# A change to a kernel

A Trainium2 kernel in Tile. Each change is traced through the code before it is run; then its result is given, and at the end why.

## The inputs

From the reference program:

~~~python
D_MODEL = 2048
BATCH = 1
SEQ = 512
DEPTH = 1
HEAD_DIM = 128
ATTN_WIDTH = D_MODEL // 2
ATTN_HEADS = ATTN_WIDTH // HEAD_DIM
POOL_WIDTH = D_MODEL // 2
POOL_WINDOWS = (2, 4, 8, 16)
POOL_GROUPS = len(POOL_WINDOWS)
POOL_GROUP_WIDTH = POOL_WIDTH // POOL_GROUPS
DILATED_PATTERNS = ((128, 1), (512, 4), (2048, 16))
SUB_BLOCK = 128
D_FF = 4 * D_MODEL
ROPE_THETA = 10000.0
LN_EPS = 1e-5
DEEPNORM_ALPHA = (2.0 * DEPTH) ** 0.25
DEEPNORM_BETA = (8.0 * DEPTH) ** -0.25
IN_SPLITS = (ATTN_WIDTH, 2 * ATTN_WIDTH, 3 * ATTN_WIDTH, 3 * ATTN_WIDTH + POOL_WIDTH,
             3 * ATTN_WIDTH + POOL_WIDTH + D_MODEL)
IN_WIDTH = 3 * ATTN_WIDTH + POOL_WIDTH + 2 * D_MODEL
kernel_name = "dilated_attn_pool_gated_hybrid_deepnorm"
_drawn_inputs = setup_inputs
def setup_inputs(seed: int = 0) -> dict:
    key = jax.random.key(seed)
    ks = jax.random.split(key, 20)
    f32 = jnp.float32
    def nrm(k, shape, fan_in, gain=1.0):
        return jax.random.normal(k, shape, f32) * (gain * fan_in ** -0.5)
    x = jax.random.normal(ks[0], (BATCH, SEQ, D_MODEL), f32)
    positions = (jnp.arange(SEQ, dtype=jnp.int32)[None, :]
                 + jax.random.randint(ks[1], (BATCH, 1), 0, 1024, dtype=jnp.int32))
    w_in = jnp.concatenate([
        nrm(ks[2], (DEPTH, D_MODEL, 2 * ATTN_WIDTH), D_MODEL),
        nrm(ks[3], (DEPTH, D_MODEL, ATTN_WIDTH), D_MODEL, DEEPNORM_BETA),
        nrm(ks[4], (DEPTH, D_MODEL, POOL_WIDTH), D_MODEL),
        nrm(ks[5], (DEPTH, D_MODEL, 2 * D_MODEL), D_MODEL),
    ], axis=-1)
    w_pool = nrm(ks[6], (DEPTH, POOL_GROUPS, POOL_GROUP_WIDTH, POOL_GROUP_WIDTH), POOL_GROUP_WIDTH)
    pool_scale = 1.0 + 0.1 * jax.random.normal(ks[7], (DEPTH, POOL_WIDTH), f32)
    w_branch_attn = nrm(ks[8], (DEPTH, ATTN_WIDTH, D_MODEL), ATTN_WIDTH, DEEPNORM_BETA)
    w_branch_pool = nrm(ks[9], (DEPTH, POOL_WIDTH, D_MODEL), POOL_WIDTH, DEEPNORM_BETA)
    w_out = nrm(ks[10], (DEPTH, D_MODEL, D_MODEL), D_MODEL, DEEPNORM_BETA)
    ln_mix_g = 1.0 + 0.05 * jax.random.normal(ks[11], (DEPTH, D_MODEL), f32)
    ln_mix_b = 0.02 * jax.random.normal(ks[12], (DEPTH, D_MODEL), f32)
    w_ff1 = nrm(ks[13], (DEPTH, D_MODEL, D_FF), D_MODEL, DEEPNORM_BETA)
    w_ff2 = nrm(ks[14], (DEPTH, D_FF, D_MODEL), D_FF, DEEPNORM_BETA)
    ln_ff_g = 1.0 + 0.05 * jax.random.normal(ks[15], (DEPTH, D_MODEL), f32)
    ln_ff_b = 0.02 * jax.random.normal(ks[16], (DEPTH, D_MODEL), f32)
    return {"x": x, "positions": positions, "w_in": w_in, "w_pool": w_pool,
            "pool_scale": pool_scale, "w_branch_attn": w_branch_attn,
            "w_branch_pool": w_branch_pool, "w_out": w_out, "ln_mix_g": ln_mix_g,
            "ln_mix_b": ln_mix_b, "w_ff1": w_ff1, "w_ff2": w_ff2,
            "ln_ff_g": ln_ff_g, "ln_ff_b": ln_ff_b}
def setup_inputs(seed=0):
    import zlib
    import numpy as np
    out = dict(_drawn_inputs(seed))
    spreads = {}
    factors = {'pool_scale': 4.09, 'w_branch_attn': 3.165, 'ln_mix_b': 2.89, 'ln_ff_b': 2.902}
    for name, (base, spread) in spreads.items():
        noise = np.random.default_rng([zlib.crc32(name.encode()), seed]).standard_normal(out[name].shape)
        drawn = base * np.exp(spread * noise) if base else spread * noise
        out[name] = __import__('jax').numpy.asarray(drawn.astype(out[name].dtype))
    for name, factor in factors.items():
        out[name] = (out[name] * factor).astype(out[name].dtype)
    return out
~~~

## The kernel

This version passes the check below.

~~~python
from contextlib import ExitStack
import numpy as np
import concourse.bass as bass
import concourse.tile as tile
from concourse import mybir
from concourse._compat import with_exitstack
F32 = mybir.dt.float32
F32R = mybir.dt.float32r
I32 = mybir.dt.int32
AF = mybir.ActivationFunctionType
OP = mybir.AluOpType
PSUM = bass.MemoryType.PSUM
P = 128
S = 512
DM = 2048
HD = 128
NH = 8
AW = 1024
PW = 1024
DFF = 8192
WINDOWS = (2, 4, 8, 16)
PATTERNS = ((128, 1), (512, 4), (2048, 16))
THETA = 10000.0
EPS = 1e-5
ALPHA = 2.0 ** 0.25
SCALE = HD ** -0.5
NEG = -3.0e38
TWO_PI = 2.0 * np.pi
KK = 2
C_MADD, C_CNT, C_ID, C_RC, C_IF, C_W = 0, 512, 1024, 1152, 1216, 1217
def shape_constants():
    c = np.zeros((P, C_W), np.float32)
    q = np.arange(P)[:, None]
    for blk in range(4):
        dist = P * (3 - blk) + q - np.arange(P)[None, :]
        cnt = np.zeros((P, P), np.float32)
        for window, dilation in PATTERNS:
            cnt += (dist >= 0) & (dist % dilation == 0) & (dist <= window)
        c[:, C_CNT + blk * P:C_CNT + (blk + 1) * P] = cnt
        c[:, C_MADD + blk * P:C_MADD + (blk + 1) * P] = np.where(cnt > 0, 0.0, NEG)
    c[:, C_ID:C_ID + P] = np.eye(P)
    for g, w in enumerate(WINDOWS):
        c[:, C_RC + 16 * g:C_RC + 16 * g + 16] = 1.0 / np.minimum(np.arange(1, 17), w)
    half = HD // 2
    f = np.float64(THETA) ** (-np.arange(half, dtype=np.float64) / half)
    c[:, C_IF] = np.concatenate([f, f])
    return c
class Group:
    def __init__(self, w, nk, mode, act, evac, toks=(0, 4), side=()):
        self.w, self.nk, self.mode, self.act, self.evac = w, nk, mode, act, evac
        self.toks, self.side = toks, list(side)
        self.before = None
        self.ps = None
        self.order = (0, 1, 2, 3)
@with_exitstack
def decoder_layer(ctx: ExitStack, tc: tile.TileContext, x, positions, w_in, w_pool, pool_scale,
                  w_branch_attn, w_branch_pool, w_out, ln_mix_g, ln_mix_b, w_ff1, w_ff2,
                  ln_ff_g, ln_ff_b, consts, vectors, out, h_parts, h_rest, y_parts):
    nc = tc.nc
    G = ctx.enter_context(tc.tile_pool(name="G", bufs=1))
    PSs = ctx.enter_context(ExitStack())
    PS = PSs.enter_context(tc.tile_pool(name="PS", bufs=1, space=PSUM))
    ctx.enter_context(tc.manual_schedule())
    cst = G.tile([P, C_W], F32, name="cst")
    vec = G.tile([P, 40], F32, name="vec")
    psc, gcol, bcol = vec[:, :8], vec[:, 8:24], vec[:, 24:40]
    nh = G.tile([P, 1], F32, name="nh")
    stats = G.tile([P, 4, 4, 6], F32, name="stats")
    mv = G.tile([P, 4, 4], F32, name="mv")
    ident = cst[:, C_ID:C_ID + P]
    def split(dst_h, dst_l, src):
        nc.scalar.activation(dst_h, src, AF.Copy)
        nc.vector.tensor_tensor(dst_l, src, dst_h.bitcast(F32), op=OP.subtract)
    def act_tiles():
        return ([G.tile([P, 4, S], F32R, name="aH", bufs=4) for _ in range(4)],
                [G.tile([P, 4, S], F32R, name="aL", bufs=4) for _ in range(4)])
    groups, steps = [], []
    def add(*a, **k):
        g = Group(*a, **k)
        groups.append(g)
        return g
    raw, hi, lo = {}, {}, {}
    def load(i):
        if not isinstance(steps[i], tuple):
            return steps[i].load()
        g, k0 = steps[i]
        raw[i] = G.tile([P, KK, 512], F32, name="wr", bufs=3)
        nc.sync.dma_start(raw[i], g.w[k0 * P:(k0 + KK) * P, :].rearrange("(k p) n -> p k n", p=P))
    def split_w(i):
        if not isinstance(steps[i], tuple):
            return steps[i].split()
        hi[i] = G.tile([P, KK, 512], F32R, name="wh", bufs=3)
        lo[i] = G.tile([P, KK, 512], F32R, name="wl", bufs=3)
        split(hi[i], lo[i], raw.pop(i))
    def mult(i, mid):
        g, k0 = steps[i]
        t0, t1 = g.toks
        wh, wl = hi.pop(i), lo.pop(i)
        nb = 4 if g.mode == "ws" else t1 - t0
        if k0 == 0 and (g.mode == "ts" or t0 == 0):
            g.ps = [PS.tile([P, 512], F32, name="mm", bufs=6) for _ in range(nb)]
        for b in range(nb):
            if b == nb // 2:
                mid()
            for k in range(KK):
                ah, al = g.act(k0 + k)
                first, last = k0 + k == 0, k0 + k == g.nk - 1
                if g.mode == "ws":
                    c = slice(b * P, (b + 1) * P)
                    t = slice(t0 * P, t1 * P)
                    o = g.ps[b][:, t]
                    pairs = ((wh[:, k, c], ah[:, t]), (wh[:, k, c], al[:, t]), (wl[:, k, c], ah[:, t]))
                else:
                    t = slice((t0 + b) * P, (t0 + b + 1) * P)
                    o = g.ps[b]
                    pairs = ((ah[:, t], wh[:, k, :]), (ah[:, t], wl[:, k, :]), (al[:, t], wh[:, k, :]))
                for j, (l, r) in enumerate(pairs):
                    nc.tensor.matmul(o, l, r, start=first and j == 0, stop=last and j == 2)
    pos = [0, 0, 0]
    late = []
    def more():
        fill(pos[1] - 2)
    def fill(i):
        while pos[1] < min(i + 3, len(steps)):
            if pos[0] == pos[1]:
                load(pos[0])
                pos[0] += 1
            split_w(pos[1])
            pos[1] += 1
            while pos[0] < min(pos[1] + 3, len(steps)):
                load(pos[0])
                pos[0] += 1
    def emit(gs):
        for g in gs:
            n = g.nk // KK
            side = list(g.side)
            if g.before is not None:
                g.before()
            for s in range(n):
                i = pos[2]
                fill(i)
                take = -(-len(side) // (n - s))
                now, side = side[:take], side[take:]
                def mid():
                    if late:
                        late.pop(0)()
                    for f in now:
                        (f[0] if isinstance(f, tuple) else f)()
                mult(i, mid)
                pos[2] += 1
                if s == n - 1:
                    for b in g.order[:len(g.ps)]:
                        g.evac(b, g.ps[b])
                for f in now:
                    if isinstance(f, tuple):
                        f[1]()
    def cols(w, n0):
        return w[:, n0:n0 + 512]
    L1s = ExitStack()
    L1 = L1s.enter_context(tc.tile_pool(name="L1", bufs=1))
    xs = []
    for c in range(4):
        xs.append(L1.tile([P, 4, 512], F32, name="xs", tag=f"mg{c}"))
    xv = x.rearrange("(t p) d -> p t d", p=P)
    xH, xL = act_tiles()
    def x_load(c, q):
        nc.sync.dma_start(xs[c][:, :, q * 256:(q + 1) * 256], xv[:, :, c * 512 + q * 256:c * 512 + (q + 1) * 256])
    def x_t(k):
        p = PS.tile([P, S], F32, name="tp", bufs=1) if k % 2 else PS.tile([P, S], F32, name="sc", bufs=1)
        for t in range(4):
            nc.tensor.transpose(p[:, t * P:(t + 1) * P], xs[k // 4][:, t, (k % 4) * P:(k % 4 + 1) * P], ident)
        split(xH[k // 4][:, k % 4, :], xL[k // 4][:, k % 4, :], p)
    def xact(k):
        return xH[k // 4][:, k % 4, :], xL[k // 4][:, k % 4, :]
    ypH = [None] * 8
    ypL = [None] * 8
    mg = [None] * 4
    qT, kT, oH, oL = [None] * NH, [None] * NH, [None] * NH, [None] * NH
    vt = {}
    uu = {}
    def u_evac(n):
        def f(b, p):
            if b % 2 == 0:
                uu[2 * n + b // 2] = TA[0].tile([P, 2, S], F32, name="uu", bufs=2)
            nc.scalar.activation(uu[2 * n + b // 2][:, b % 2, :], p, AF.Copy)
        return f
    wp = {}
    def wpool_load():
        wp["r"] = L1.tile([P, 4, 2, 256], F32, name="wpr", tag="mg0")
        wp["h"] = L1.tile([P, 4, 2, 256], F32R, name="wph", tag="mg1")
        wp["l"] = L1.tile([P, 4, 2, 256], F32R, name="wpl", tag="mg2")
        for g in range(4):
            nc.sync.dma_start(wp["r"][:, g], w_pool[g].rearrange("(k p) d -> p k d", p=P))
    def wpool_split():
        split(wp["h"], wp["l"], wp["r"])
    pooled = {}
    def pool_sum(g):
        u = uu[g]
        s, m = u, 1
        while m < WINDOWS[g]:
            d = TA[0].tile([P, 2, S], F32, name="ss", bufs=2)
            nc.vector.tensor_copy(d[:, :, :m], s[:, :, :m])
            nc.vector.tensor_add(d[:, :, m:], s[:, :, m:], s[:, :, :S - m])
            s, m = d, 2 * m
        pooled[g] = s
    def pool_diff(g):
        s, u = pooled[g], uu.pop(g)
        d = s
        rc = cst[:, C_RC + 16 * g:C_RC + 16 * g + 16]
        for b in range(2):
            nc.vector.tensor_mul(d[:, b, :16], s[:, b, :16], rc)
        nc.vector.tensor_sub(d[:, :, :16], d[:, :, :16], u[:, :, :16])
        nc.vector.scalar_tensor_tensor(d[:, :, 16:], s[:, :, 16:], 1.0 / WINDOWS[g], u[:, :, 16:],
                                       op0=OP.mult, op1=OP.subtract)
        hl = L1.tile([P, 2, 2, S], F32R, name="phl", tag="mg3")
        split(hl[:, 0], hl[:, 1], d)
        pooled[g] = (hl[:, 0], hl[:, 1])
    def pool_map(g):
        h, l = pooled.pop(g)
        for b in range(2):
            p = PS.tile([P, S], F32, name="tp" if b else "sc", bufs=1)
            for k in range(2):
                c = slice(b * P, (b + 1) * P)
                for j, (a, r) in enumerate(((wp["h"], h), (wp["h"], l), (wp["l"], h))):
                    nc.tensor.matmul(p, a[:, g, k, c], r[:, k, :], start=k == 0 and j == 0,
                                     stop=k == 1 and j == 2)
            e = 2 * g + b
            ypH[e] = L1.tile([P, S], F32R, name="ypH", tag=f"q{e}")
            ypL[e] = L1.tile([P, S], F32R, name="ypL", tag=f"k{e}")
            nc.scalar.activation(ypH[e], p, AF.Copy, scale=psc[:, e:e + 1])
            nc.vector.scalar_tensor_tensor(ypL[e], p, psc[:, e:e + 1], ypH[e].bitcast(F32),
                                           op0=OP.mult, op1=OP.subtract)
    def yp_evac(n):
        def f(b, p):
            if b == 0:
                mg[n] = L1.tile([P, 4, S], F32, name="mg", tag=f"mg{n}")
            nc.scalar.activation(mg[n][:, b, :], p, AF.Copy)
        return f
    rope = {}
    def rope_tables():
        pi = TB[0].tile([P, S], I32, name="pi")
        nc.sync.dma_start(pi, bass.AP(tensor=positions.tensor, offset=positions.offset, ap=[[0, P], [1, S]]))
        ang = TB[0].tile([P, S], F32, name="ang")
        nc.vector.tensor_copy(ang, pi)
        nc.vector.tensor_scalar(ang, ang, cst[:, C_IF:C_IF + 1], None, op0=OP.mult)
        n = TB[0].tile([P, S], F32, name="n")
        magic = 12582912.0
        nc.vector.tensor_scalar(n, ang, 1.0 / TWO_PI, magic, op0=OP.mult, op1=OP.add)
        nc.vector.tensor_scalar(n, n, magic, None, op0=OP.subtract)
        c1 = 6.28125
        c2 = float(np.float32(np.floor((TWO_PI - c1) * 2.0 ** 21) / 2.0 ** 21))
        c3 = TWO_PI - c1 - c2
        for c in (c1, c2, c3):
            nc.vector.scalar_tensor_tensor(ang, n, -c, ang, op0=OP.mult, op1=OP.add)
        nc.vector.tensor_scalar(ang, ang, 3.1415925, -3.1415925, op0=OP.min, op1=OP.max)
        sn = TB[0].tile([P, S], F32, name="sn")
        cs = TB[0].tile([P, S], F32, name="cs")
        nc.scalar.activation(n, ang, AF.Abs)
        nc.scalar.activation(sn, ang, AF.Sin)
        hp = TB[0].tile([P, 1], F32, name="hp")
        nc.vector.memset(hp, float(np.pi / 2))
        nc.scalar.activation(cs, n, AF.Sin, bias=hp, scale=-1.0)
        nc.vector.tensor_scalar(sn[64:], sn[64:], -1.0, None, op0=OP.mult)
        rope["s"], rope["c"] = sn, cs
    def qk_evac(dst, n, letter):
        def f(b, p):
            h = 4 * n + b
            dst[h] = L1.tile([P, S], F32, name=letter + "T", tag=f"{letter}{h}")
            a = TB[0].tile([P, S], F32, name="ra", bufs=2)
            r = TB[0].tile([P, S], F32, name="rb", bufs=2)
            nc.vector.tensor_mul(r[:64], p[64:], rope["s"][64:])
            nc.vector.tensor_mul(r[64:], p[:64], rope["s"][:64])
            nc.vector.tensor_mul(a, p, rope["c"])
            nc.vector.tensor_add(dst[h], a, r)
        return f
    def v_evac(n):
        def f(b, p):
            if not vt:
                vt["v"] = L1.tile([P, 4, AW], F32, name="v")
            nc.scalar.activation(vt["v"][:, b, n * 512:(n + 1) * 512], p, AF.Copy)
        return f
    sm, pT, st = {}, {}, {}
    def s1a(i):
        h, qb = divmod(i, 4)
        n = (qb + 1) * P
        p = PS.tile([P, S], F32, name="sc", bufs=1)
        nc.tensor.matmul(p[:, :n], qT[h][:, qb * P:(qb + 1) * P], kT[h][:, :n], start=True, stop=True)
        sm[i] = TC[0].tile([P, S], F32, name="sm", bufs=4)
        st[i] = TC[0].tile([P, 4], F32, name="st", bufs=4)
        o = C_MADD + (3 - qb) * P
        nc.vector.tensor_add(sm[i][:, :n], p[:, :n], cst[:, o:o + n])
        nc.vector.reduce_max(st[i][:, 0:1], sm[i][:, :n], axis=mybir.AxisListType.X)
        nc.vector.tensor_scalar(st[i][:, 1:2], st[i][:, 0:1], -SCALE, None, op0=OP.mult)
        nc.scalar.activation(sm[i][:, :n], sm[i][:, :n], AF.Exp, bias=st[i][:, 1:2], scale=SCALE)
    def s1b(i):
        h, qb = divmod(i, 4)
        n = (qb + 1) * P
        o = C_CNT + (3 - qb) * P
        nc.vector.scalar_tensor_tensor(sm[i][:, :n], sm[i][:, :n], 1.0, cst[:, o:o + n], op0=OP.mult,
                                       op1=OP.mult, accum_out=st[i][:, 2:3])
        nc.vector.reciprocal(st[i][:, 3:4], st[i][:, 2:3])
        nc.scalar.activation(sm[i][:, :n], sm[i][:, :n], AF.Copy, scale=st[i][:, 3:4])
    def s2(i):
        h, qb = divmod(i, 4)
        if qb == 0:
            pT[h] = TC[0].tile([P, 4, S], F32, name="pT")
        p = PS.tile([P, S], F32, name="tp", bufs=1)
        for k in range(qb + 1):
            nc.tensor.transpose(p[:, k * P:(k + 1) * P], sm[i][:, k * P:(k + 1) * P], ident)
        nc.vector.tensor_copy(pT[h][:, :qb + 1, qb * P:(qb + 1) * P],
                              p[:, :(qb + 1) * P].rearrange("p (k q) -> p k q", q=P))
        sm.pop(i)
    def s3(h):
        p = PS.tile([P, S], F32, name="tp", bufs=1)
        for k in range(4):
            nc.tensor.matmul(p[:, k * P:], vt["v"][:, k, h * HD:(h + 1) * HD], pT[h][:, k, k * P:],
                             start=k == 0, stop=k == 3)
        oH[h] = L1.tile([P, S], F32R, name="oH", tag=f"q{h}")
        oL[h] = L1.tile([P, S], F32R, name="oL", tag=f"k{h}")
        split(oH[h], oL[h], p)
    def attention(s):
        def mid():
            if 0 <= s - 1 < 32:
                s1b(s - 1)
            if 0 <= s - 3 < 32:
                s2(s - 3)
            if s < 32:
                s1a(s)
        def end():
            if 0 <= s - 3 < 32 and (s - 3) % 4 == 3:
                s3((s - 3) // 4)
        return mid, end
    def gp_evac(n):
        def f(b, p):
            g = TC[0].tile([P, S], F32, name="sg", bufs=2)
            nc.scalar.activation(g, p, AF.Sigmoid)
            nc.vector.tensor_mul(mg[n][:, b, :], mg[n][:, b, :], g)
        return f
    sA = {}
    def ga_evac(n):
        def f(b, p):
            if b == 0:
                sA[n] = TC[0].tile([P, 4, S], F32, name="sA", tag="pT", bufs=1)
            nc.scalar.activation(sA[n][:, b, :], p, AF.Sigmoid)
        return f
    mH, mL = [None] * 4, [None] * 4
    def ba_evac(n):
        def f(b, p):
            nc.vector.tensor_mul(sA[n][:, b, :], sA[n][:, b, :], p)
            nc.vector.tensor_add(mg[n][:, b, :], mg[n][:, b, :], sA[n][:, b, :])
        return f
    def m_split(n):
        def f():
            mH[n] = G.tile([P, 4, S], F32R, name="aH", bufs=4)
            mL[n] = G.tile([P, 4, S], F32R, name="aL", bufs=4)
            for b in range(4):
                split(mH[n][:, b, :], mL[n][:, b, :], mg[n][:, b, :])
        return f
    L2 = {}
    acc = []
    yv = x.rearrange("(t p) d -> p t d", p=P)
    def o_evac(n, t0):
        def f(b, p):
            t = t0 + b
            a = acc[t][:, n * 512:(n + 1) * 512]
            nc.vector.scalar_tensor_tensor(a, a, ALPHA, p, op0=OP.mult, op1=OP.add)
            nc.vector.bn_stats(stats[:, t, n, :], a)
        return f
    def ln_stat(t):
        nc.vector.bn_aggr(mv[:, t, 0:2], stats[:, t])
        nc.vector.tensor_scalar(mv[:, t, 2:3], mv[:, t, 1:2], EPS, None, op0=OP.add)
        nc.gpsimd.tensor_tensor(mv[:, t, 3:4], mv[:, t, 2:3], nh, op=OP.pow)
    yH, yL = mH, mL
    def ln1_norm(t0):
        for t in (t0, t0 + 1):
            ln_stat(t)
        for t in (t0, t0 + 1):
            nc.vector.tensor_scalar(acc[t], acc[t], mv[:, t, 0:1], mv[:, t, 3:4],
                                    op0=OP.subtract, op1=OP.mult)
    def ln1_t(t0, j):
        p = PS.tile([P, 2, 2 * P], F32, name="sc" if j % 2 else "tp", bufs=1)
        y = L2["p"].tile([P, 2, 2 * P], F32, name="rl", bufs=2)
        for e in range(2):
            k = 2 * j + e
            for t in range(2):
                nc.tensor.transpose(p[:, e, t * P:(t + 1) * P], acc[t0 + t][:, k * P:(k + 1) * P], ident)
        for e in range(2):
            k = 2 * j + e
            nc.scalar.activation(y[:, e], p[:, e], AF.Identity, bias=bcol[:, k:k + 1], scale=gcol[:, k:k + 1])
        c = slice(2 * j % 4, 2 * j % 4 + 2)
        t = slice(t0 * P, (t0 + 2) * P)
        split(yH[j // 2][:, c, t], yL[j // 2][:, c, t], y)
    def ln1_side(t0):
        return [lambda: ln1_norm(t0)] + [lambda j=j: ln1_t(t0, j) for j in range(8)]
    def ln1_finish(t, op, v):
        nc.vector.tensor_tensor(acc[t], acc[t], L2[v], op=op)
    def y_save(t):
        if t < 2:
            for n in (1, 3):
                c = slice(n * 512, (n + 1) * 512)
                nc.vector.tensor_tensor(acc[t + 2][:, c], acc[t + 2][:, c], acc[t][:, c], op=OP.subtract)
        nc.gpsimd.dma_start(y_parts[t], acc[t])
    def yact(k):
        return yH[k // 4][:, k % 4, :], yL[k // 4][:, k % 4, :]
    def ff1_evac(g):
        R = {}
        def parts(j):
            tags = ("h4", "h5", "h6") if j == 0 or g == 15 else ("h1", "h2", "h3")
            r = R.pop(j)
            for d, a, b, op in ((4, 0, 2, OP.add), (5, 4, 1, OP.subtract), (6, 1, 0, OP.subtract), (7, 3, 5, OP.subtract)):
                nc.vector.tensor_tensor(r[:, d], r[:, a], r[:, b], op=op)
            h = L2["p"].tile([P, 8, 256], F32R, name="hpH", tag=tags[1])
            l = L2["p"].tile([P, 8, 256], F32R, name="hpL", tag=tags[2])
            s = 0 if g >= 14 else 1
            split(h[:, s:], l[:, s:], r[:, s:])
            q = 2 * (g % 2) + j
            for e, v in enumerate((h, l)):
                nc.gpsimd.dma_start(h_parts[g // 2, e, :, :, q].rearrange("s p f -> p s f"), v[:, 1:].bitcast(F32))
                if g >= 14:
                    nc.gpsimd.dma_start(h_rest[e, :, q], v[:, 0].bitcast(F32))
        r4, todo = [], []
        def f(b, p):
            if g < 15:
                r = L2["p"].tile([P, S], F32, name="rl", bufs=2)
            else:
                if not r4:
                    r4.append(L2["p"].tile([P, 4, S], F32, name="r4", tag="w4"))
                r = r4[0][:, b]
            nc.scalar.activation(r, p, AF.Relu)
            if g == 15:
                todo.append((b, r))
                if len(todo) == 4:
                    for b, r in todo:
                        rest_of(b, r)
            else:
                rest_of(b, r)
        def rest_of(b, r):
            j = b % 2
            if b < 2:
                R[j] = L2["p"].tile([P, 8, 256], F32, name="hpR", tag="h4" if j == 0 or g == 15 else "h1")
            nc.scalar.activation(R[j][:, 2 * (b // 2):2 * (b // 2) + 2], r, AF.Square)
            if b >= 2:
                if g == 15:
                    parts(j)
                else:
                    late.append(lambda: parts(j))
        return f
    MO = (("11", 1), ("21", 3), ("22", 7), ("11", 4), ("E", 6), ("22", 5), ("21", 2))
    first_tags = {"11": "w0", "21": "w1", "22": "w2", "12": "w3", "E": "w4"}
    hop, part, PS2 = {}, {}, [None]
    seeded = {1: (2, 0), 2: (2, 512), 6: (0, 0), 3: (0, 512)}
    def h_load(c, m):
        v = L2["p"].tile([P, 2, 4, 256], F32R, name="hop", tag=f"h{m}")
        for e in range(2):
            nc.gpsimd.dma_start(v[:, e], h_parts[c, e, MO[m][1] - 1])
        hop[m] = v
    def w_rows(c, k):
        return w_ff2[c * 1024:(c + 1) * 1024].rearrange("(a k b p) n -> k p a b n", a=2, k=2, b=2)[k]
    class Unit:
        def __init__(self, c, u):
            self.c, self.u, self.b, self.tag, self.next = c, u, {}, {}, None
        def get(self, role):
            self.b[role] = L2["p"].tile([P, 4, 512], F32, name="w2", tag=self.tag[role])
            if role != "E":
                k, n = int(role[0]) - 1, int(role[1]) - 1
                c0 = self.u * 1024 + n * 512
                for a in range(2):
                    nc.sync.dma_start(self.b[role][:, 2 * a:2 * a + 2], w_rows(self.c, k)[:, a, :, c0:c0 + 512])
        def give(self, role, new):
            if self.next is None:
                spare.append(self.tag[role])
            else:
                self.next.tag[new] = self.tag[role]
                if new != "E":
                    self.next.get(new)
    class Piece:
        def __init__(self, unit, j):
            self.u, self.j = unit, j
        def load(self):
            pass
        def split(self):
            u, j = self.u, self.j
            b = u.b
            m, half = divmod(j, 2)
            self.h = G.tile([P, KK, 512], F32R, name="wh", bufs=3)
            self.l = G.tile([P, KK, 512], F32R, name="wl", bufs=3)
            split(self.h, self.l, b[MO[m][0]][:, 2 * half:2 * half + 2])
            tt = nc.vector.tensor_tensor
            if j == 3:
                tt(b["11"], b["12"], b["11"], op=OP.subtract)
            elif j == 5:
                u.get("E")
                tt(b["E"], b["22"], b["12"], op=OP.subtract)
                u.give("12", "11")
            elif j == 7:
                tt(b["22"], b["22"], b["11"], op=OP.subtract)
                u.give("11", "21")
            elif j == 9:
                tt(b["21"], b["21"], b["22"], op=OP.subtract)
                u.give("E", "22")
            elif j == 11:
                u.give("22", "12")
            elif j == 13:
                u.give("21", "E")
        def mult(self):
            u, (m, half) = self.u, divmod(self.j, 2)
            if half == 0:
                u.ps = PS2[0].tile([P, 2, 512], F32, name="pp", bufs=4)
            a = hop[m]
            for t in range(2):
                for k in range(KK):
                    q = 2 * half + k
                    s = slice(t * P, (t + 1) * P)
                    ah, al = a[:, 0, q, s], a[:, 1, q, s]
                    for j, (l, r) in enumerate(((ah, self.h[:, k]), (ah, self.l[:, k]), (al, self.h[:, k]))):
                        nc.tensor.matmul(u.ps[:, t], l, r, start=q + j == 0, stop=q == 3 and j == 2)
            if half:
                p = part[u.u, m]
                if u.c == 0 and m not in seeded:
                    nc.scalar.activation(p, u.ps, AF.Copy)
                else:
                    nc.vector.tensor_tensor(p, p, u.ps, op=OP.add)
                if u.u == 1:
                    h_load(u.c + 1, m)
                elif u.c == 7 and m in (2, 3, 4):
                    tail_load(m)
    spare, kept, rest, rows = [], [], {}, {}
    def bcast(v):
        return bass.AP(tensor=v.tensor, offset=v.offset, ap=[[0, P], [1, DM]])
    def tail_load(m):
        if m == 2:
            rest["h"] = L2["p"].tile([P, 2, 4, 256], F32R, name="hop", tag="h2")
            for e in range(2):
                nc.gpsimd.dma_start(rest["h"][:, e], h_rest[e])
        else:
            rest[m] = L2["p"].tile([P, DM], F32, name="ln", tag=f"h{m}")
            nc.gpsimd.dma_start(rest[m], bcast(ln_ff_g if m == 3 else ln_ff_b))
    class Last:
        def __init__(self, j):
            self.j = j
        def load(self):
            n, k, a = self.j // 4, self.j // 2 % 2, self.j % 2
            self.r = G.tile([P, KK, 512], F32, name="wr", bufs=3)
            nc.sync.dma_start(self.r, w_rows(7, k)[:, a, :, (2 + n) * 512:(3 + n) * 512])
        def split(self):
            if self.j < 3:
                h = G.tile([P, KK, 512], F32R, name="wh", bufs=3)
                l = G.tile([P, KK, 512], F32R, name="wl", bufs=3)
            else:
                v = L2["p"].tile([P, 2, KK, 512], F32R, name="wk", tag=spare.pop(0))
                h, l = v[:, 0], v[:, 1]
            split(h, l, self.r)
            kept.append((h, l))
    def combine(u):
        def f(m, a, b):
            return lambda: nc.vector.tensor_tensor(part[u, m], part[u, a], part[u, b], op=OP.add)
        return [f(5, 0, 5), f(4, 5, 4), f(2, 2, 5), f(2, 2, 3), f(6, 6, 4), f(3, 3, 4), f(1, 1, 0)]
    def block(t, n):
        return rows[n // 2, t // 2][:, t % 2, n % 2]
    ov = out.rearrange("(t p) d -> p t d", p=P)
    def ln_out(t):
        ln_stat(t)
        for u in range(2):
            a, c = rows[u, t // 2][:, t % 2], slice(u * 1024, (u + 1) * 1024)
            g, b = (rest[m][:, c].rearrange("p (n c) -> p n c", n=2) for m in (3, 4))
            nc.vector.scalar_tensor_tensor(a, a, mv[:, t, 0:1], g, op0=OP.subtract, op1=OP.mult)
            nc.vector.scalar_tensor_tensor(a, a, mv[:, t, 3:4], b, op0=OP.mult, op1=OP.add)
            nc.sync.dma_start(ov[:, t, c], a.rearrange("p n c -> p (n c)"))
    OFF = {"q": 0, "k": AW, "v": 2 * AW, "u": 3 * AW, "ga": 3 * AW + PW, "gp": 3 * AW + PW + DM}
    def win(name, n):
        return cols(w_in, OFF[name] + n * 512)
    U = [add(win("u", n), 16, "ws", xact, u_evac(n)) for n in range(2)]
    V = [add(win("v", n), 16, "ts", xact, v_evac(n)) for n in range(2)]
    Bp = [add(cols(w_branch_pool, n * 512), 8, "ws", lambda k: (ypH[k], ypL[k]), yp_evac(n)) for n in range(4)]
    Q = [add(win("q", n), 16, "ws", xact, qk_evac(qT, n, "q")) for n in range(2)]
    K = [add(win("k", n), 16, "ws", xact, qk_evac(kT, n, "k")) for n in range(2)]
    GP = [add(win("gp", n), 16, "ws", xact, gp_evac(n)) for n in range(4)]
    GB = []
    for n in range(4):
        GB.append(add(win("ga", n), 16, "ws", xact, ga_evac(n)))
        GB.append(add(cols(w_branch_attn, n * 512), 8, "ws", lambda k: (oH[k], oL[k]), ba_evac(n)))
    mact = lambda k: (mH[k // 4][:, k % 4, :], mL[k // 4][:, k % 4, :])
    O = [add(cols(w_out, n * 512), 16, "ts", mact, o_evac(n, 0)) for n in range(3)]
    O += [add(cols(w_out, 1536), 16, "ts", mact, o_evac(3, t0), toks=(t0, t0 + 2)) for t0 in (0, 2)]
    F = [add(cols(w_ff1, 0), 16, "ws", yact, lambda b, p: None, toks=(0, 2)),
         add(cols(w_ff1, 0), 16, "ws", yact, ff1_evac(0), toks=(2, 4))]
    F += [add(cols(w_ff1, n * 512), 16, "ws", yact, ff1_evac(n)) for n in range(1, 16)]
    for g in F:
        g.order = (0, 2, 1, 3)
    units = [Unit(c, u) for c in range(8) for u in range(2)][:-1]
    for a, b in zip(units, units[1:]):
        a.next = b
    units[0].tag = dict(first_tags)
    pieces = [Piece(u, j) for u in units for j in range(14)]
    for g in groups:
        for k in range(0, g.nk, KK):
            steps.append((g, k))
    steps += pieces + [Last(j) for j in range(8)]
    TA, TB, TC = [None], [None], [None]
    nc.scalar.dma_start(cst[:, C_ID:C_ID + P], consts[:, C_ID:C_ID + P])
    for c, q, w in ((0, 0, 0), (0, 1, 1), (1, 0, 2), (1, 1, None), (2, 0, None), (2, 1, None), (3, 0, None), (3, 1, None)):
        x_load(c, q)
        if w is not None:
            load(w)
    pos[0] = 3
    nc.scalar.dma_start(vec, vectors)
    nc.scalar.dma_start(cst[:, C_ID + P:], consts[:, C_ID + P:])
    nc.scalar.dma_start(cst[:, :C_ID], consts[:, :C_ID])
    nc.vector.memset(nh, -0.5)
    warm = L1.tile([P, 512], mybir.dt.bfloat16, name="warm", tag="q0")
    nc.vector.memset(warm, 0.0)
    p = PS.tile([P, 512], F32, name="mm", bufs=6)
    for i in range(8):
        nc.tensor.matmul(p, warm[:, :P], warm, start=True, stop=True)
    x_t(0)
    x_t(1)
    U[0].side = [lambda k=k: x_t(k) for k in range(2, 16)] + [wpool_load]
    with tc.tile_pool(name="TA", bufs=1) as TA[0]:
        U[1].side = [wpool_split]
        for g in range(4):
            (U[1], V[0])[g // 2].side += [lambda g=g: pool_sum(g), lambda g=g: pool_diff(g), lambda g=g: pool_map(g)]
        emit(U)
        emit(V)
        emit(Bp[:1])
    with tc.tile_pool(name="TB", bufs=1) as TB[0]:
        Bp[2].side = [rope_tables]
        emit(Bp[1:])
        emit(Q + K)
    with tc.tile_pool(name="TC", bufs=1) as TC[0]:
        at = [attention(s) for s in range(36)]
        for n in range(4):
            GP[n].side = at[8 * n:8 * n + 8]
        GB[0].side = at[32:]
        emit(GP)
        for n in range(4):
            if n == 3:
                GB[7].side = [m_split(0), m_split(1), m_split(2)]
            emit(GB[2 * n:2 * n + 2])
        m_split(3)()
    L1s.close()
    L2s = ctx.enter_context(ExitStack())
    L2["p"] = L2s.enter_context(tc.tile_pool(name="L2", bufs=1))
    for t in range(4):
        acc.append(L2["p"].tile([P, DM], F32, name="acc", tag=f"w{t}"))
        nc.scalar.dma_start(acc[t], yv[:, t])
    L2["g"] = L2["p"].tile([P, DM], F32, name="ln", tag="h0")
    L2["b"] = L2["p"].tile([P, DM], F32, name="ln", tag="w4")
    for v, w in (("g", ln_mix_g), ("b", ln_mix_b)):
        nc.scalar.dma_start(L2[v], bcast(w))
    l0, l2 = ln1_side(0), ln1_side(2)
    nop = lambda: None
    O[4].side = [l0[0], nop] + l0[1:7]
    F[0].side = [(l2[0], l0[7]), l0[8]] + l2[1:7]
    F[1].side = [l2[7], l2[8]] + [nop] * 6
    F[2].side = [lambda v=v: nc.scalar.activation(L2[v], L2[v], AF.Copy, scale=ALPHA) for v in "gb"]
    for t in range(4):
        F[2].side.append(lambda t=t: ln1_finish(t, OP.mult, "g"))
        F[3].side.append(lambda t=t: ln1_finish(t, OP.add, "b"))
    F[4].side = [lambda t=t: y_save(t) for t in range(4)]
    F[15].side = [lambda r=r: units[0].get(r) for r in ("11", "21", "22", "12")] + [lambda: h_load(0, 0)]
    F[16].side = [nop] * 4 + [lambda m=m: h_load(0, m) for m in (1, 2, 3)]
    emit(O)
    emit(F[:1])
    F[1].ps = F[0].ps
    emit(F[1:])
    PSs.close()
    PS2[0] = ctx.enter_context(tc.tile_pool(name="PS2", bufs=1, space=PSUM))
    for m in (4, 5, 6):
        h_load(0, m)
    tiles = [G.tile([P, 2, 2, 512], F32, name="part", tag="aH" if i < 4 else "aL", bufs=4) for i in range(7)]
    for u in range(2):
        for i, (a, b) in enumerate(((1, 2), (6, 3))):
            part[u, a], part[u, b] = tiles[2 * u + i][:, :, 0], tiles[2 * u + i][:, :, 1]
            rows[u, 1 - i] = tiles[2 * u + i]
        part[u, 0], part[u, 4], part[u, 5] = tiles[4 + u][:, 0], tiles[4 + u][:, 1], tiles[6][:, u]
        for m, (t, c) in seeded.items():
            c += u * 1024
            nc.sync.dma_start(part[u, m], y_parts[t:t + 2, :, c:c + 512].rearrange("t p c -> p t c"))
    for p in pieces:
        fill(pos[2])
        if late:
            late.pop(0)()
        p.mult()
        pos[2] += 1
        if p.j == 13 and (p.u.c, p.u.u) == (6, 1):
            late.extend(combine(1))
    late.extend(combine(0))
    for n in range(2):
        for t in range(4):
            late.append(lambda t=t, n=n: nc.vector.bn_stats(stats[:, t, n, :], block(t, n)))
    for t in range(4):
        ps = PS2[0].tile([P, 2, 512], F32, name="pp", bufs=4)
        s = slice(t % 2 * P, (t % 2 + 1) * P)
        for j in range(8):
            if t == 0:
                more()
            n, k, a = j // 4, j // 2 % 2, j % 2
            op = (rest["h"], hop[6], hop[0], hop[1])[2 * (t // 2) + k]
            h, l = kept[j]
            for e in range(KK):
                ah, al = op[:, 0, 2 * a + e, s], op[:, 1, 2 * a + e, s]
                for i, (x0, w0) in enumerate(((ah, h[:, e]), (ah, l[:, e]), (al, h[:, e]))):
                    nc.tensor.matmul(ps[:, n], x0, w0, start=j % 4 + e + i == 0, stop=j % 4 == 3 and e == 1 and i == 2)
        while late:
            late.pop(0)()
        v = rows[1, t // 2][:, t % 2]
        nc.vector.tensor_tensor(v, v, ps, op=OP.add)
        for n in (2, 3):
            nc.vector.bn_stats(stats[:, t, n, :], block(t, n))
        ln_out(t)
_INS = ["x", "positions", "w_in", "w_pool", "pool_scale", "w_branch_attn", "w_branch_pool", "w_out",
        "ln_mix_g", "ln_mix_b", "w_ff1", "w_ff2", "ln_ff_g", "ln_ff_b"]
def kernel(**inputs):
    import concourse.bacc as bacc
    from concourse.bass_utils import run_bass_kernel_spmd
    nc = bacc.Bacc("TRN2", target_bir_lowering=False, num_devices=1)
    arrays, args = {}, []
    def give(name, a):
        a = np.ascontiguousarray(a)
        arrays[f"in_{name}"] = a
        args.append(nc.dram_tensor(f"in_{name}", a.shape, mybir.dt.from_np(a.dtype), kind="ExternalInput").ap())
    for name in _INS:
        give(name, np.asarray(inputs[name])[0])
    give("consts", shape_constants())
    give("vectors", np.concatenate([np.asarray(inputs[n])[0].reshape(-1, P).T
                                    for n in ("pool_scale", "ln_mix_g", "ln_mix_b")], axis=1))
    args.append(nc.dram_tensor("out_0", (S, DM), F32, kind="ExternalOutput").ap())
    args.append(nc.dram_tensor("h_parts", (8, 2, 7, P, 4, 256), F32, kind="Internal").ap())
    args.append(nc.dram_tensor("h_rest", (2, P, 4, 256), F32, kind="Internal").ap())
    args.append(nc.dram_tensor("y_parts", (4, P, DM), F32, kind="Internal").ap())
    with tile.TileContext(nc) as tc:
        decoder_layer(tc, *args)
    r = run_bass_kernel_spmd(nc, [arrays], core_ids=[0])
    return r.results[0]["out_0"].reshape(1, S, DM)
~~~

## The check

Each version is built for the chip and then run in the instruction-level simulator with its race detector on. The run must end, and the outputs must be finite and agree with the reference within bounds. A version can fail by a data race, a semaphore race, a deadlock, NaN or inf, wrong values, a read of memory that it has not written, or a refusal by the build. The simulator fills memory that was never written with NaN and refuses most reads of bytes that still belong to an earlier tile. Tile gives a tile its slot at its first write; tiles of one tag take their slots in the order in which the code first writes them, while other ready work may be reordered; a deadlock over slots is found when the kernel is built.

## Change 1, to the kernel above

~~~diff
--- before.py
+++ after.py
@@ -403,47 +403,38 @@
     def yact(k):
         return yH[k // 4][:, k % 4, :], yL[k // 4][:, k % 4, :]
     def ff1_evac(g):
+        def parts(j):
+            a, b, c = ("h1", "h2", "h3") if j else ("h4", "h5", "h6")
+            r = R[j]
+            for d, x0, x1, op in ((4, 0, 2, OP.add), (5, 4, 1, OP.subtract), (6, 1, 0, OP.subtract), (7, 3, 5, OP.subtract)):
+                nc.vector.tensor_tensor(r[:, d], r[:, x0], r[:, x1], op=op)
+            h = L2["p"].tile([P, 7, 256], F32R, name="hpH", tag=b)
+            l = L2["p"].tile([P, 7, 256], F32R, name="hpL", tag=c)
+            split(h, l, r[:, 1:])
+            for e, v in enumerate((h, l)):
+                nc.gpsimd.dma_start(h_parts[g // 2, e, :, :, 2 * (g % 2) + j].rearrange("s p f -> p s f"), v.bitcast(F32))
+        def plain_parts():
+            h = L2["p"].tile([P, 2, 4, 256], F32R, name="hpH", tag="h5")
+            l = L2["p"].tile([P, 2, 4, 256], F32R, name="hpL", tag="h6")
+            split(h, l, R["all"])
+            for e, v in enumerate((h, l)):
+                for j in range(2):
+                    nc.gpsimd.dma_start(h_rest[e, :, :, 2 * (g % 2) + j], v[:, j].bitcast(F32))
         R = {}
-        def parts(j):
-            tags = ("h4", "h5", "h6") if j == 0 or g == 15 else ("h1", "h2", "h3")
-            r = R.pop(j)
-            for d, a, b, op in ((4, 0, 2, OP.add), (5, 4, 1, OP.subtract), (6, 1, 0, OP.subtract), (7, 3, 5, OP.subtract)):
-                nc.vector.tensor_tensor(r[:, d], r[:, a], r[:, b], op=op)
-            h = L2["p"].tile([P, 8, 256], F32R, name="hpH", tag=tags[1])
-            l = L2["p"].tile([P, 8, 256], F32R, name="hpL", tag=tags[2])
-            s = 0 if g >= 14 else 1
-            split(h[:, s:], l[:, s:], r[:, s:])
-            q = 2 * (g % 2) + j
-            for e, v in enumerate((h, l)):
-                nc.gpsimd.dma_start(h_parts[g // 2, e, :, :, q].rearrange("s p f -> p s f"), v[:, 1:].bitcast(F32))
-                if g >= 14:
-                    nc.gpsimd.dma_start(h_rest[e, :, q], v[:, 0].bitcast(F32))
-        r4, todo = [], []
-        def f(b, p):
-            if g < 15:
-                r = L2["p"].tile([P, S], F32, name="rl", bufs=2)
-            else:
-                if not r4:
-                    r4.append(L2["p"].tile([P, 4, S], F32, name="r4", tag="w4"))
-                r = r4[0][:, b]
-            nc.scalar.activation(r, p, AF.Relu)
-            if g == 15:
-                todo.append((b, r))
-                if len(todo) == 4:
-                    for b, r in todo:
-                        rest_of(b, r)
-            else:
-                rest_of(b, r)
-        def rest_of(b, r):
-            j = b % 2
-            if b < 2:
-                R[j] = L2["p"].tile([P, 8, 256], F32, name="hpR", tag="h4" if j == 0 or g == 15 else "h1")
-            nc.scalar.activation(R[j][:, 2 * (b // 2):2 * (b // 2) + 2], r, AF.Square)
-            if b >= 2:
-                if g == 15:
-                    parts(j)
+        def f(b, p):
+            if not R:
+                if g < 14:
+                    for j in range(2):
+                        R[j] = L2["p"].tile([P, 8, 256], F32, name="hpR", tag=("h4", "h1")[j])
                 else:
-                    late.append(lambda: parts(j))
+                    R["all"] = L2["p"].tile([P, 2, 4, 256], F32, name="hpR", tag="h4")
+                    R[0], R[1] = R["all"][:, 0], R["all"][:, 1]
+            t = lambda b: R[b % 2][:, 2 * (b // 2):2 * (b // 2) + 2]
+            nc.scalar.activation(t(b), p, AF.Relu)
+            if b == 3:
+                for b in range(4):
+                    nc.scalar.activation(t(b), t(b), AF.Square)
+                late.extend([lambda: parts(0), lambda: parts(1)] if g < 14 else [plain_parts])
         return f
     MO = (("11", 1), ("21", 3), ("22", 7), ("11", 4), ("E", 6), ("22", 5), ("21", 2))
     first_tags = {"11": "w0", "21": "w1", "22": "w2", "12": "w3", "E": "w4"}
@@ -520,37 +511,45 @@
                     nc.scalar.activation(p, u.ps, AF.Copy)
                 else:
                     nc.vector.tensor_tensor(p, p, u.ps, op=OP.add)
-                if u.u == 1:
+                if u.u == 1 and u.c < 6:
                     h_load(u.c + 1, m)
-                elif u.c == 7 and m in (2, 3, 4):
+                elif u.u == 1:
                     tail_load(m)
-    spare, kept, rest, rows = [], [], {}, {}
+    spare, rest, rows = [], {}, {}
     def bcast(v):
         return bass.AP(tensor=v.tensor, offset=v.offset, ap=[[0, P], [1, DM]])
     def tail_load(m):
-        if m == 2:
-            rest["h"] = L2["p"].tile([P, 2, 4, 256], F32R, name="hop", tag="h2")
+        if m < 4:
+            rest[m] = L2["p"].tile([P, 2, 4, 256], F32R, name="hop", tag=f"h{m}")
             for e in range(2):
-                nc.gpsimd.dma_start(rest["h"][:, e], h_rest[e])
-        else:
+                nc.gpsimd.dma_start(rest[m][:, e], h_rest[e, :, m])
+        elif m < 6:
             rest[m] = L2["p"].tile([P, DM], F32, name="ln", tag=f"h{m}")
-            nc.gpsimd.dma_start(rest[m], bcast(ln_ff_g if m == 3 else ln_ff_b))
+            nc.gpsimd.dma_start(rest[m], bcast(ln_ff_g if m == 4 else ln_ff_b))
     class Last:
         def __init__(self, j):
-            self.j = j
+            self.n, self.k, self.a = j // 4, j // 2 % 2, j % 2
+            self.ring = j < 11
         def load(self):
-            n, k, a = self.j // 4, self.j // 2 % 2, self.j % 2
             self.r = G.tile([P, KK, 512], F32, name="wr", bufs=3)
-            nc.sync.dma_start(self.r, w_rows(7, k)[:, a, :, (2 + n) * 512:(3 + n) * 512])
+            nc.sync.dma_start(self.r, w_rows(7, self.k)[:, self.a, :, self.n * 512:(self.n + 1) * 512])
+        def mult(self, t, o):
+            op = rest[2 * self.k + t // 2]
+            s = slice(t % 2 * P, (t % 2 + 1) * P)
+            for e in range(KK):
+                q = 2 * self.a + e
+                ah, al = op[:, 0, q, s], op[:, 1, q, s]
+                first, last = self.k + q == 0, self.k == 1 and q == 3
+                for i, (l, r) in enumerate(((ah, self.h[:, e]), (ah, self.l[:, e]), (al, self.h[:, e]))):
+                    nc.tensor.matmul(o, l, r, start=first and i == 0, stop=last and i == 2)
         def split(self):
-            if self.j < 3:
-                h = G.tile([P, KK, 512], F32R, name="wh", bufs=3)
-                l = G.tile([P, KK, 512], F32R, name="wl", bufs=3)
+            if self.ring:
+                self.h = G.tile([P, KK, 512], F32R, name="wh", bufs=3)
+                self.l = G.tile([P, KK, 512], F32R, name="wl", bufs=3)
             else:
                 v = L2["p"].tile([P, 2, KK, 512], F32R, name="wk", tag=spare.pop(0))
-                h, l = v[:, 0], v[:, 1]
-            split(h, l, self.r)
-            kept.append((h, l))
+                self.h, self.l = v[:, 0], v[:, 1]
+            split(self.h, self.l, self.r)
     def combine(u):
         def f(m, a, b):
             return lambda: nc.vector.tensor_tensor(part[u, m], part[u, a], part[u, b], op=OP.add)
@@ -562,7 +561,7 @@
         ln_stat(t)
         for u in range(2):
             a, c = rows[u, t // 2][:, t % 2], slice(u * 1024, (u + 1) * 1024)
-            g, b = (rest[m][:, c].rearrange("p (n c) -> p n c", n=2) for m in (3, 4))
+            g, b = (rest[m][:, c].rearrange("p (n c) -> p n c", n=2) for m in (4, 5))
             nc.vector.scalar_tensor_tensor(a, a, mv[:, t, 0:1], g, op0=OP.subtract, op1=OP.mult)
             nc.vector.scalar_tensor_tensor(a, a, mv[:, t, 3:4], b, op0=OP.mult, op1=OP.add)
             nc.sync.dma_start(ov[:, t, c], a.rearrange("p n c -> p (n c)"))
@@ -587,7 +586,7 @@
     F += [add(cols(w_ff1, n * 512), 16, "ws", yact, ff1_evac(n)) for n in range(1, 16)]
     for g in F:
         g.order = (0, 2, 1, 3)
-    units = [Unit(c, u) for c in range(8) for u in range(2)][:-1]
+    units = [Unit(c, u) for c in range(7) for u in range(2)]
     for a, b in zip(units, units[1:]):
         a.next = b
     units[0].tag = dict(first_tags)
@@ -595,7 +594,8 @@
     for g in groups:
         for k in range(0, g.nk, KK):
             steps.append((g, k))
-    steps += pieces + [Last(j) for j in range(8)]
+    ends = [Last(j) for j in range(16)]
+    steps += pieces + ends
     TA, TB, TC = [None], [None], [None]
     nc.scalar.dma_start(cst[:, C_ID:C_ID + P], consts[:, C_ID:C_ID + P])
     for c, q, w in ((0, 0, 0), (0, 1, 1), (1, 0, 2), (1, 1, None), (2, 0, None), (2, 1, None), (3, 0, None), (3, 1, None)):
@@ -665,8 +665,7 @@
     emit(F[1:])
     PSs.close()
     PS2[0] = ctx.enter_context(tc.tile_pool(name="PS2", bufs=1, space=PSUM))
-    for m in (4, 5, 6):
-        h_load(0, m)
+    late.extend(lambda m=m: h_load(0, m) for m in (4, 5, 6))
     tiles = [G.tile([P, 2, 2, 512], F32, name="part", tag="aH" if i < 4 else "aL", bufs=4) for i in range(7)]
     for u in range(2):
         for i, (a, b) in enumerate(((1, 2), (6, 3))):
@@ -682,25 +681,30 @@
             late.pop(0)()
         p.mult()
         pos[2] += 1
-        if p.j == 13 and (p.u.c, p.u.u) == (6, 1):
-            late.extend(combine(1))
-    late.extend(combine(0))
+    late.extend(combine(0) + combine(1))
     for n in range(2):
+        ps = [PS2[0].tile([P, 2, 512], F32, name="pp", bufs=4) for _ in range(2)]
+        for g in ends[4 * n:4 * n + 4]:
+            fill(pos[2])
+            for t in range(4):
+                g.mult(t, ps[t // 2][:, t % 2])
+                if late:
+                    late.pop(0)()
+            pos[2] += 1
+        for T in range(2):
+            v = rows[0, T][:, :, n]
+            nc.vector.tensor_tensor(v, v, ps[T], op=OP.add)
         for t in range(4):
             late.append(lambda t=t, n=n: nc.vector.bn_stats(stats[:, t, n, :], block(t, n)))
     for t in range(4):
         ps = PS2[0].tile([P, 2, 512], F32, name="pp", bufs=4)
-        s = slice(t % 2 * P, (t % 2 + 1) * P)
-        for j in range(8):
+        for g in ends[8:]:
             if t == 0:
-                more()
-            n, k, a = j // 4, j // 2 % 2, j % 2
-            op = (rest["h"], hop[6], hop[0], hop[1])[2 * (t // 2) + k]
-            h, l = kept[j]
-            for e in range(KK):
-                ah, al = op[:, 0, 2 * a + e, s], op[:, 1, 2 * a + e, s]
-                for i, (x0, w0) in enumerate(((ah, h[:, e]), (ah, l[:, e]), (al, h[:, e]))):
-                    nc.tensor.matmul(ps[:, n], x0, w0, start=j % 4 + e + i == 0, stop=j % 4 == 3 and e == 1 and i == 2)
+                fill(pos[2])
+                pos[2] += 1
+                if late:
+                    late.pop(0)()
+            g.mult(t, ps[:, g.n - 2])
         while late:
             late.pop(0)()
         v = rows[1, t // 2][:, t % 2]
@@ -725,8 +729,8 @@
     give("vectors", np.concatenate([np.asarray(inputs[n])[0].reshape(-1, P).T
                                     for n in ("pool_scale", "ln_mix_g", "ln_mix_b")], axis=1))
     args.append(nc.dram_tensor("out_0", (S, DM), F32, kind="ExternalOutput").ap())
-    args.append(nc.dram_tensor("h_parts", (8, 2, 7, P, 4, 256), F32, kind="Internal").ap())
-    args.append(nc.dram_tensor("h_rest", (2, P, 4, 256), F32, kind="Internal").ap())
+    args.append(nc.dram_tensor("h_parts", (7, 2, 7, P, 4, 256), F32, kind="Internal").ap())
+    args.append(nc.dram_tensor("h_rest", (2, P, 4, 4, 256), F32, kind="Internal").ap())
     args.append(nc.dram_tensor("y_parts", (4, P, DM), F32, kind="Internal").ap())
     with tile.TileContext(nc) as tc:
         decoder_layer(tc, *args)
~~~

### Trace

1. Hunks in order, without judgement.
- `ff1_evac`: ReLU now goes from PSUM straight into `R`, and four in-place squares follow. `parts` serves g<14 (tags h4/h5/h6 and h1/h2/h3, tiles of 7). `plain_parts` serves g=14 and 15 (h4, h5, h6) and writes `h_rest`. Tile `r4` on w4 goes.
- `Piece.mult`: `h_load` only for `u.c < 6`, otherwise `tail_load(m)` for every m.
- `tail_load`: m 0..3 give `rest[m]` from `h_rest[e, :, m]`, m 4 and 5 give gain and bias, m 6 nothing.
- `Last`: 16 steps, ring for j<11, spare tags after; new `mult`.
- `ln_out` reads rest 4 and 5. `units` becomes 7x2. `ends` joins `steps`.
- `h_load(0, 4..6)` moves into `late`.
- Tail: both combines queued after the pieces, then the new two-pass loop over n with PSUM tag pp, then the per-t loop.
- DRAM: `h_parts` 7 chunks, `h_rest` (2,P,4,4,256).

2. Evacuation shapes. With order (0,2,1,3), b=0 and b=2 write `R[0][:, 0:2]` and `R[0][:, 2:4]`; b=1 and b=3 write `R[1]`. The input is `[P,512]` and the output `[P,2,256]`, 512 elements each; the earlier square had the same pair of shapes. Both are fp32 and ScalarE may read PSUM. Are the squares reached before the last ReLU? `if b == 3` is the last call, so all four slices exist. `t` takes b as its own parameter, so reusing the name b in the loop is harmless. `if not R` fires only on the first call.

3. Slots of R for g<14. Both `tile()` calls come at b=0, but h1 is first written at b=1. Does h4 still belong to group g-1? Its reader `parts(0)` was put in `late` and popped at step 0 of this group, `parts(1)` at step 1; evacuation is after step 7. Slots 0..3 come from the squares, and 4..7 are made in order: 4 from 0,2; 5 from 4,1; 6 from 1,0; 7 from 3,5. Everything in `r[:, 1:]` is written before `split`.

4. `h_parts`. The tile is `[P,7,256]`. `h_parts[g // 2, e, :, :, q]` is `[7,P,256]`, rearranged to `[P,7,256]`. For g=0..13 the chunk is 0..6, which fits the new leading 7. Slot s of DRAM is R index s+1, and `h_load` reads `MO[m][1] - 1`, consistent. Units run c=0..6 and `h_load(u.c + 1, m)` stops at c=5, so the largest chunk read is 6.

5. Groups 14 and 15. `R["all"]` is `[P,2,4,256]`, 8 KiB, and every d of both j is written: j=b%2, d=2*(b//2)+token half. `h_rest[e, :, :, 2*(g%2)+j]` is `[P,4,256]`, matching `v[:, j]`. q takes 0,1 for g=14 and 2,3 for g=15, so all 4x4 blocks are written. No space growth: hop and ln tiles on the same tags are 8 KiB too.

6. Tag traffic near the boundary. g=13's `parts(1)` uses h1,h2,h3 in F[15] step 1; `h_load(0, 1..3)` runs in F[16] steps 4..6, later. g=14's R on h4 is read by `plain_parts` at F[16] step 0; g=15's R takes h4 after step 7. Then `late` holds plain_parts(15), h_load 4, 5, 6, popped at pieces 0..3. Is hop[4] needed sooner? m=4 is first multiplied at piece 8, hop[5] at 10, hop[6] at 12. On the GpSimd queue the stores out of h5/h6 precede the loads into them, and the loads wait only for splits and stores written earlier, so no wait runs backwards. The Skill's "DMA: Bandwidth & Descriptors" says a DMA reading what another wrote needs its completion semaphore; the `h_rest` reads are in unit (6,1), and Tile draws that wait through the tracked access, as with `h_parts`.

7. Tail loads. In unit (6,1), `tail_load(m)` follows the final multiply with hop[m], since `u.u == 1` is the second user of that operand. `rest[0..3]` take h0..h3 and `rest[4]`, `rest[5]` take h4, h5. hop[6] is only abandoned. fp32 to fp32r goes through `nc.gpsimd`, the queue where a cast is allowed.

8. Index algebra in `Last`. `w_rows(7,k)[:, a]` is rows a*512 + k*256 + b*128 + p of the last chunk. Group 14+a gives feature block b'=2k+j there, stored at d=2k+T, q=2a+j. `mult` uses `rest[2 * self.k + t // 2]` and q=2a+e against `h[:, e]`: row a*512 + k*256 + e*128, equal. s picks 128 tokens within the 256 half. Start fires for k=0, a=0, e=0, i=0 and stop for k=1, a=1, e=1, i=2. The order k0a0, k0a1, k1a0, k1a1 matches j=0..3, so all 1024 rows enter once.

9. PSUM. Each pp tile is 4 KiB, two banks; four fill all eight. In pass n, t=0,1 write `ps[0]` and t=2,3 `ps[1]`, each output a full bank. Four accumulation groups are open together; do their start flags clear each other? The Skill's PSUM page confines the clear to one 2 KiB bank, and each has its own. First writes are ps[0] then ps[1], in allocation order. The previous holders' adds are already emitted on VectorE, so no slot cycle. The n=1 pair and t=0, t=1 tiles reuse slots whose adds were emitted earlier.

10. Combines. Do the adds of ps meet uncombined parts? `late` gets 7+7=14 entries; pass n=0 offers 4x4=16 pops, so all 14 are emitted before `rows[0, T][:, :, 0] += ps[T]`. They need all chunk sums; those ended with unit (6,1). Rows: T=1 holds parts 1 and 2, T=0 holds 6 and 3, giving n=0,1. `rows[0, T][:, :, n]` is `[P,2,512]` indexed by t%2, as ps is. Pass n=1 pops the n=0 statistics after their add; the n=1 statistics are emitted after theirs and drain before `ln_out(0)`. Columns 2,3 receive `ps[:, g.n - 2]`.

11. Weight ring. Steps 0..10 take wh/wl with three slots. At ends[8], fill splits up to ends[10], which takes the slot of ends[7], already multiplied. At ends[9], fill reaches ends[11], a spare tag, so ends 8, 9, 10 survive all four t passes. j=11..15 need five tags. The last unit, whose next is None, appends at j=5, 7, 9, 11, 13: tags of 12, 11, E, 22, 21, exactly five, all before ends[11] is split. The w2 readers are earlier splits and subtracts, and 8 KiB equals 8 KiB. pos[2] is advanced after `fill` in both loops, and min with `len(steps)` stops it.

12. Removed names. `kept` and `rest["h"]` have no reader left, and `more` is defined but unused. w4 still passes from L2["b"] (last read in F[3]) to unit 0's E. Seeded parts and `y_parts` are untouched, and the plain product in place of the seven-product scheme for the last chunk adds no error term.

13. Weighing. No fault was found. The riskiest access is the wh/wl data of ends 8..10 kept across four passes beside later splits; `self.ring = j < 11` with five spare tags closes it. Next is the combine order, closed by 16 pops against 14 entries. The forecast is a pass.

Verdict before the run: it passes the check (chance of passing: 91 in 100).

### Result

The version passed the check.

## Why change 1 passed

A near version deadlocked:

~~~text
DeadlockException: Deadlock detected!
Tile hop_12063 (needed by I-12064, InstDMACopy from kernel.py::446) is waiting for a slot of tag 'h4' of pool 'L2' (bufs=1); all of that tag's slots are held by hpR_12050.
Tile w2_12153 (needed by I-12154, InstDMACopy from kernel.py::459) is waiting for a slot of tag 'w3' of pool 'L2' (bufs=1); all of that tag's slots are held by w2_11652.
If the tiles on a line above must be live at the same time, raise bufs= for their tag or give some of them another tag.
  line 736, in kernel: with tile.TileContext(nc) as tc:
~~~

From that version to this one:

~~~diff
--- before.py
+++ after.py
@@ -666,6 +666,5 @@
     PSs.close()
     PS2[0] = ctx.enter_context(tc.tile_pool(name="PS2", bufs=1, space=PSUM))
-    for m in (4, 5, 6):
-        h_load(0, m)
+    late.extend(lambda m=m: h_load(0, m) for m in (4, 5, 6))
     tiles = [G.tile([P, 2, 2, 512], F32, name="part", tag="aH" if i < 4 else "aL", bufs=4) for i in range(7)]
     for u in range(2):
~~~

The tightest place is tag `"h4"` after the last feed-forward group. For g=15 `R["all"]` takes `h4` at its first ReLU, and its reader is only queued: `late.extend(... else [plain_parts])`. Tag `h4` has one slot, and `hop[4]` wants it next. The line `late.extend(lambda m=m: h_load(0, m) for m in (4, 5, 6))` puts the loads behind `plain_parts` in the same list. Because `late.pop(0)()` takes the front, piece 0 emits `plain_parts`, and pieces 1, 2 and 3 emit the loads. `hop[4]` is first multiplied at piece 8.

The near version called `h_load(0, m)` at once, so the hop tile was first written before `plain_parts` had been emitted. The message gives this pair: `hop_12063` waits for `'h4'`, held by `hpR_12050`. The second line, `w2_12153` waiting for `w3`, is likely a consequence of the same block.

The starting kernel could load directly because for g=15 `parts(j)` ran inside the evacuation and `late` held nothing for that group. The rule, that tiles of one tag are first written in code order and a slot stays held until its readers are done, comes from the stated check and the message.

The trace in hindsight. The forecast was right, and step 6 decided it: it sets out `plain_parts(15)`, then loads 4, 5 and 6, "popped at pieces 0..3", and finds that "no wait runs backwards". It does not say that the g=15 tile on `h4` stays held until `plain_parts`, and step 13 ranks the `wh`/`wl` ring as riskiest instead. Recounted: 16 pops against 14 combine entries, five spare tags for `ends[11]` to `ends[15]`, largest chunk read 6, and `hop[4]` needed at piece 8. The pass settles the doubts about the weight ring, the combine order and the PSUM reuse in the simulator; a run on a chip is not run.

To carry over. When a change moves a tile's last reader into a deferred list, check that every later tile of the same single-slot tag is first written after that list entry is emitted, loads issued directly after the loop included.
